# A change to a kernel

A Trainium2 kernel in Tile. Each change is traced through the code before it is run; then its result is given, and at the end why.

## The inputs

From the reference program:

~~~python
D_MODEL = 1024
BATCH = 1
SEQ = 2048
DEPTH = 1
DEC_BATCH = 8
DEC_SEQ = 4
PAST_LEN = 16384
PAGE_SIZE = 128
D_MIX = D_MODEL
GLA_HEADS = 4
GLA_DV = (D_MIX // 2) // GLA_HEADS
GLA_DK = GLA_DV // 2
GLA_KW = GLA_HEADS * GLA_DK
GLA_VW = GLA_HEADS * GLA_DV
GLA_GATE_RANK = 16
GLA_GATE_TAU = 16.0
SSD_INNER = D_MIX - GLA_VW
SSD_HEAD_DIM = 64
SSD_HEADS = SSD_INNER // SSD_HEAD_DIM
SSD_GROUPS = 2
SSD_STATE = 128
SSD_CONV = 4
SSD_CONV_CH = SSD_INNER + 2 * SSD_GROUPS * SSD_STATE
CHUNK = 64
MEM_LEN = 256
XA_HEADS = 4
XA_HEAD_DIM = D_MODEL // XA_HEADS
D_FF = -(-8 * D_MODEL // (3 * 256)) * 256
IN_SIZES = (GLA_KW, GLA_KW, GLA_VW, GLA_VW, GLA_GATE_RANK, SSD_INNER, SSD_CONV_CH, SSD_HEADS)
IN_COLS = sum(IN_SIZES)
EPS = 1e-6
kernel_name = 'hymba_gla_ssd_xmem_step'
~~~

The reference program's inputs, by name, type and shape:

~~~text
x_prompt: float32 [1, 2048, 1024]
x_sample: float32 [8, 4, 1024]
mem_prompt: float32 [1, 256, 1024]
state_gla: float32 [1, 8, 4, 64, 128]
state_ssm: float32 [1, 8, 8, 64, 128]
state_conv: float32 [1, 8, 3, 1024]
cache_mem_k: float32 [1, 8, 256, 4, 256]
cache_mem_v: float32 [1, 8, 256, 4, 256]
ln_mix_pre: float32 [1, 1024]
ln_mix_post: float32 [1, 1024]
w_in: float32 [1, 1024, 3096]
gla_gate_w2: float32 [1, 16, 256]
gla_gate_b: float32 [1, 256]
gla_norm_w: float32 [1, 128]
ssd_conv_w: float32 [1, 4, 1024]
ssd_conv_b: float32 [1, 1024]
ssd_dt_bias: float32 [1, 8]
ssd_A_log: float32 [1, 8]
ssd_D: float32 [1, 8]
ssd_norm_w: float32 [1, 512]
w_out: float32 [1, 1024, 1024]
ln_xa_pre: float32 [1, 1024]
ln_xa_post: float32 [1, 1024]
mem_norm_w: float32 [1, 1024]
w_xq: float32 [1, 1024, 1024]
w_xk: float32 [1, 1024, 1024]
w_xv: float32 [1, 1024, 1024]
w_xo: float32 [1, 1024, 1024]
ln_ffn_pre: float32 [1, 1024]
ln_ffn_post: float32 [1, 1024]
w_gate: float32 [1, 1024, 2816]
w_up: float32 [1, 1024, 2816]
w_down: float32 [1, 2816, 1024]
~~~

## The kernel

This version passes the check below. Parts that the changes do not touch are left out, as marked.

~~~python
from collections import deque
from contextlib import ExitStack
import numpy as np
import concourse.bass as bass
import concourse.tile as tile
from concourse import mybir
from concourse._compat import with_exitstack
from concourse.masks import make_identity
F32 = mybir.dt.float32
F32R = mybir.dt.float32r
I32 = mybir.dt.int32
AF = mybir.ActivationFunctionType
# ... lines 13 to 31 left out
def hymba_kernel(ctx: ExitStack, tc: tile.TileContext, a: dict, o: dict, dbg: dict | None = None):
# ... lines 33 to 51 left out
    def step(q):
        while q:
# ... lines 54 to 58 left out
    def drain(q):
        while q:
# ... lines 61 to 67 left out
    NJ = seq // 256
    mixT = tc.dram_tile([NJ, P, 2048], F32, name="mixT")
# ... lines 70 to 96 left out
        with tc.high_priority(offset=AHEAD):
# ... lines 98 to 154 left out
    def right_pool(name):
        return actx.enter_context(tc.tile_pool(name=name, bufs=1, side="right", reuse_waits="tile"))
# ... lines 157 to 344 left out
    def quad_sums(i, w):
        pa2 = late["pa2"]
        for u in range(4):
            for c in (slice(0, 256), slice(256, 512)):
# ... lines 349 to 358 left out
                for out, x, y in ((4, 2, 0), (5, 3, 4), (2, 3, 2), (1, 1, 5)):
                    d = nc.vector.tensor_tensor(t[out], t[x], t[y], op=ALU.subtract)
                    if behind is not None:
# ... lines 362 to 440 left out
    def block(b):
# ... lines 442 to 702 left out
        def chunks(first, second, tile0):
# ... lines 704 to 706 left out
            for c in range(NCH):
                if y is not None:
# ... lines 709 to 854 left out
    def sample_mixer():
      mixS, rsel, rmk = (sm2[n] for n in ("mixS", "rsel", "rmk"))
      with ExitStack() as mctx:
        def pool(name):
            return tc.tile_pool(name=name, bufs=1, side="right", reuse_waits="tile")
# ... lines 860 to 896 left out
        def ahead_of(name, shape, src, bufs=3):
# ... lines 898 to 1141 left out
        for part, name in ((sample_ssd, "sm1"), (sample_gla, "sm2")):
            with pool(name) as pm:
                yield from part()
    def residual(parts, ss, rows, xs, of=None):
        st = small.tile([P, 8], F32, name="st", bufs=2)
# ... lines 1147 to 1157 left out
    def s_proj(units, act, out, ss, gain):
# ... lines 1159 to 1168 left out
        for n in range(2):
# ... lines 1170 to 1180 left out
            if ss is not None:
# ... lines 1182 to 1185 left out
    def s_T(src, gain, scale):
# ... lines 1187 to 1191 left out
        if gain is not None:
# ... lines 1193 to 1198 left out
    def samples():
        nonlocal ps_
        yield from sample_mixer()
        with tc.tile_pool(name="ps", bufs=1, side="right", reuse_waits="tile") as ps_:
            for st in (s_mix, s_query, s_attend, s_out):
                yield from st()
    def s_mix():
        m = ps_.tile([NS, D], F32, name="s_h")
        ss = small.tile([P, 8], F32, name="s_sq", bufs=1)
        yield from s_proj(a["w_out"], sm2["mixS"], m, ss, "ln_mix_post")
# ... lines 1209 to 1220 left out
    def s_query():
        q = ps_.tile([NS, D], F32, name="s_x")
        yield from s_proj(a["w_xq"], sv["hT"], q, None, None)
# ... lines 1224 to 1293 left out
    def s_out():
        m = ps_.tile([NS, D], F32, name="s_x")
        ss = small.tile([P, 8], F32, name="s_sq", bufs=1)
        yield from s_proj(a["w_xo"], sv["oT"], m, ss, "ln_xa_post")
# ... lines 1298 to 1302 left out
    pf, praw, pst = (ctx.enter_context(tc.tile_pool(name=n, bufs=1, reuse_waits="tile")) for n in ("pf", "praw", "pst"))
# ... lines 1304 to 1307 left out
    pg = pd = samp2 = s_f = pxb = rw = pg2 = None
# ... lines 1309 to 1321 left out
    xp = tc.dram_tile([7, NJ, P, 512], F32, name="xp")
    xq = tc.dram_tile([NJ, P, 2048], F32, name="xq")
    pT = tc.dram_tile([NJ, P, 2048], F32, name="pT")
    aT = tc.dram_tile([NJ, P, 2, NU, 2, P], F32, name="aT")
    wT = tc.dram_tile([4, P, NU, 512], F32, name="wT")
    yp = tc.dram_tile([NJ, P, 2048], F32, name="yp")
    BLOCKS = [list(range(j, min(j + 4, NJ))) for j in range(0, NJ, 4)]
# ... lines 1329 to 1332 left out
        return pst.tile([P, 1024], F32, name="st", bufs=3)
    chain, seen = {}, [None]
    def pin(loose=False):
# ... lines 1336 to 1338 left out
        while k and traced[k - 1] is not seen[0]:
# ... lines 1340 to 1441 left out
    class Pieces:
# ... lines 1443 to 1447 left out
                self.load()
        def load(self, room=stage):
            n = self.n + len(self.q)
            if n < len(self.flat):
                self.q.append((*self.flat[n][2](room()), room is stage))
        def larger(self):
            if self.n == len(self.flat):
                return
            i, end, _ = self.flat[self.n]
            if i not in self.at:
                k = made[0] % 7
                if k in inside and inside[k] not in spent:
                    return
                made[0] += 1
                inside[k] = self.k, i
                r = room(k)
                if self.wide:
                    e = room4(k)
                    self.at[i] = [r[:, c * 1024:(c + 1) * 1024] for c in range(2)], [r[:, 2048:3072], e]
                else:
                    self.at[i] = r[:, 0:RW], r[:, RW:2 * RW]
            v, at, again = self.q.popleft()
            hi, lo = (at(r) for r in self.at[i])
            nc.scalar.activation(hi, v, AF.Copy)
            self.n += 1
            def smaller():
                nc.vector.tensor_tensor(lo, v, f(hi), op=ALU.subtract)
                if end:
                    self.full.add(i)
                if again:
                    self.load()
            self.lo = smaller
        def smaller(self):
            if self.lo:
                self.lo()
                self.lo = None
        def step(self):
            self.larger()
            self.smaller()
        def done(self):
            return self.n == len(self.flat)
        def moving(self, i, k):
            if self.wide:
                return [r[k // 2][:, k % 2 * 512:(k % 2 + 1) * 512] for r in self.at[i]]
            return [r[:, k * self.w:(k + 1) * self.w] for r in self.at[i]]
    def pieces_w(k, w, t, u0, n):
        wd = lambda h, e: w[h, u0:u0 + n, :, e * 512:(e + 1) * 512].rearrange("u p c -> p u c")
        ts = lambda i: t[i][:, u0:u0 + n]
        srcs = [wd(0, 0), wd(0, 1), ts(1), ts(0), ts(2), wd(1, 1), ts(3)]
        def part(i, k0, k1):
            def load(t):
                v = t[:, 0:(k1 - k0) * 512]
                nc.sync.dma_start(out=v.rearrange("p (k c) -> p k c", c=512), in_=srcs[i][:, k0:k1])
                return v, lambda r: r[k0 // 2] if n == 4 else r[:, k0 * 512:k1 * 512]
            return load
        cuts = [(0, 2), (2, n)] if n > 2 else [(0, n)]
        return Pieces(k, [[part(i, *c) for c in cuts] for i in range(7)], 512, 3, n == 4)
    def pieces_g(k, blk):
        js = BLOCKS[blk]
        def part(i, k0):
            def load(t):
                nc.sync.dma_start(out=t.rearrange("p (j c) -> p j c", c=256),
                                  in_=xp[i, js[0]:js[0] + 4][:, :, k0 * P:(k0 + 2) * P].rearrange("j p c -> p j c"))
                return t.rearrange("p (j k c) -> p k j c", k=2, c=P), lambda r: r[k0 // 2].rearrange("p (k j c) -> p k j c", k=2, c=P)
            return load
        return Pieces(k, [[part(i, 0), part(i, 2)] for i in range(7)], 512, 3, True)
    gain = {}
    later = []
    filling = [False]
    def gain_row(pool, src):
        gain[src] = pool.tile([P, D], F32, name="ga")
        nc.sync.dma_start(out=gain[src], in_=a[src].broadcast_to([P, D]))
    def rows(j, m):
        return slice((2 * j + m) * P, (2 * j + m + 1) * P)
    def add_rows(t, src):
        nc.gpsimd.dma_start(out=t, in_=src, accum_op=ALU.add)
    def rstd_rows(ss):
        st = small.tile([P, 8], F32, name="sq3", bufs=4)
        nc.vector.tensor_tensor(st[:, 0:1], ss[:, 0:1], ss[:, 1:2], op=ALU.add)
        return rstd_of(st[:, 0:1], "rs", D)
# ... lines 1528 to 1534 stand in the diff
        for _ in range(n):
            yield
    def quads(j, post, squares):
        y, ss, both = {}, {}, {}
        def ev(name, ps):
            m, n = divmod(AT[KEEP.get(name, name)], 2)
            if m not in y:
                y[m] = px.tile([P, D], F32, name="y", bufs=5)
                if squares:
                    ss[m] = small.tile([P, 8], F32, name="sq2", bufs=8)
            t = half(y[m])[n]
            if name in KEEP or name == "C21":
                nc.scalar.copy(t, ps)
            else:
                nc.vector.tensor_tensor(t, ps, t, op=ALU.add)
            if name in KEEP:
                return
            if squares:
                later.append(lambda: nc.scalar.activation(mxt(), t, AF.Square, accum_out=ss[m][:, n:n + 1]))
            if name in ("C12", "C21"):
                posts.append(post(j, m, y[m], ss.get(m), both))
        return ev
    def turned(u, by=None):
        ps = [mxt(), mxt()]
        for kt in range(KT):
            nc.tensor.transpose(ps[kt // 4][:, kt % 4 * P:(kt % 4 + 1) * P], u[:, kt * P:(kt + 1) * P], ident)
        for n in range(2):
            d = half(u)[n]
            if by is None:
                nc.scalar.copy(d, ps[n])
            elif n == 0:
                for kk in range(4):
                    nc.scalar.activation(d[:, kk * P:(kk + 1) * P], ps[n][:, kk * P:(kk + 1) * P], AF.Copy, scale=by[:, kk:kk + 1])
            else:
                nc.vector.tensor_tensor(d.rearrange("p (k t) -> p k t", t=P), ps[n].rearrange("p (k t) -> p k t", t=P),
                                        by[:, 4:8].unsqueeze(2).broadcast_to([P, 4, P]), op=ALU.mult)
    def after_rows(j, m, y, ss, ga, x):
        yield
        if x is not None:
            u = row_u(j)
            nc.sync.dma_start(out=u, in_=x[rows(j, m)])
# ... lines 1576 to 1597 stand in the diff
        yield
        rs = rstd_rows(s2)
        yield
        if x is None:
            u = row_u(j)
        nc.scalar.activation(u, y, AF.Copy, scale=rs[:, 0:1])
        yield
        return u
    def after_mix(j, m, y, ss, _):
        u = yield from after_rows(j, m, y, ss, "ln_mix_post", a["x"])
        yield
        turned(u)
        yield
        nc.gpsimd.dma_start(out=xq[j][:, m * D:(m + 1) * D], in_=u)
    def after_scores(j, m, y, *_):
        yv = y.rearrange("p (h m) -> p h m", m=MEM)
        sm = small.tile([P, 8], F32, name="sm")
        nm = small.tile([P, 8], F32, name="nm")
        yield
        nc.vector.tensor_reduce(nm[:, 0:4], yv, axis=mybir.AxisListType.X, op=ALU.max, negate=True)
        for h0 in (0, 2):
            yield
            for hd in (h0, h0 + 1):
                nc.scalar.activation(yv[:, hd], yv[:, hd], AF.Exp, bias=nm[:, hd:hd + 1], accum_out=sm[:, hd:hd + 1])
        yield
        nc.vector.reciprocal(sm[:, 0:4], sm[:, 0:4])
        u = row_u(j)
        for hd in (1, 3, 0, 2):
            t = u[:, hd * MEM:(hd + 1) * MEM]
            if hd % 2:
                nc.vector.tensor_scalar(t, yv[:, hd], sm[:, hd:hd + 1], None, op0=ALU.mult)
            else:
                nc.scalar.activation(t, yv[:, hd], AF.Copy, scale=sm[:, hd:hd + 1])
        yield
        yield
        turned(u)
        yield
        nc.gpsimd.dma_start(out=pT[j][:, m * D:(m + 1) * D], in_=u)
    def after_values(j, m, y, ss, both):
        u = yield from after_rows(j, m, y, ss, "ln_xa_post", None)
        yield
        turned(u, gff)
        both[m] = u
        yield
        def put(i, t, at):
            nc.gpsimd.dma_start(out=xp[i, j], in_=t[:, at * 512:(at + 1) * 512])
        if m == 0:
            put(1, u, 1)
            put(0, u, 0)
            return
        put(5, u, 1)
        t, b1 = stage() if j < 3 else row_u(4) if j < 5 else y, both[0]
        for _ in sums(512, b1, u, t):
            put(3, t, 0)
            put(2, t, 1)
# ... lines 1653 to 1659 stand in the diff
            if i not in sg:
                sg[i] = pg.tile([P, 512], F32, name="sg", bufs=4)
            t = sg[i]
            if name in KEEP:
                nc.scalar.copy(t, ps)
            elif name == "C21":
                nc.scalar.activation(t, ps, AF.Silu)
            else:
                nc.vector.tensor_tensor(t, ps, t, op=ALU.add)
                later.append(lambda: nc.scalar.activation(t, t, AF.Silu))
        return ev
    def evac_up(sg, blk, u):
        t3 = {}
        j0 = BLOCKS[blk][0]
        def ev(name, ps):
            if name in KEEP:
                two[0] += 1
                t = t3[KEEP[name]] = (pg2 if pg2 and two[0] % 4 < 2 else pg).tile([P, 512], F32, name="t", bufs=2)
                nc.scalar.copy(t, ps)
                return
            i = AT[name]
            if name != "C21":
                t = t3[name]
                nc.vector.tensor_tensor(t, ps, t, op=ALU.add)
                nc.vector.tensor_tensor(t, t, sg[i], op=ALU.mult)
            else:
                t = sg[i]
                nc.vector.tensor_tensor(t, ps, t, op=ALU.mult)
            nc.gpsimd.dma_start(out=aT[j0:j0 + 4, :, i % 2, u, i // 2].rearrange("j p c -> p j c"), in_=t.rearrange("p (j c) -> p j c", c=P))
        return ev
    held_s, EARLY, two = [], 4, [0]
    def sample_up(n):
        _, (u, m), _ = work[n]
        for h, raw in enumerate(units[n].raw):
            v = raw.rearrange("p (c k t) -> p c k t", c=2, t=P)
            for kt in range(4):
                nc.tensor.matmul(held_s[2][32 * kt:32 * kt + 32, m * 256:(m + 1) * 256], lhsT=sm2["xsT"][:, 4 * h + kt], rhs=v[:, :, kt],
                                 start=h == 0, stop=h == 1, tile_position=(0, 32 * kt))
        if m:
            posts.append(sample_feature(u))
    def sample_feature(u):
        ps, pt = held_s[2:]
        t = rw.tile([P, 512], F32, name="sf")[:NS]
        yield
        nc.vector.tensor_copy(t, ps[0:32])
        yield
        for g in range(1, 4):
            nc.vector.tensor_tensor(t, ps[32 * g:32 * g + 32], t, op=ALU.add)
            yield
        nc.scalar.activation(t[:, 0:256], t[:, 0:256], AF.Silu)
        yield
        nc.vector.tensor_tensor(t[:, 0:256], t[:, 0:256], t[:, 256:512], op=ALU.mult)
        yield
        for c in range(2):
            nc.tensor.transpose(pt[:, c * NS:(c + 1) * NS], t[:, c * P:(c + 1) * P], ident[:NS, :NS])
        yield
        nc.vector.tensor_copy(s_f[:, 2 * u:2 * u + 2], pt[:, 0:2 * NS].rearrange("p (c t) -> p c t", t=NS))
        there[0] = u + 1
    def after_down(j, m, y, ss):
        yield
        rs = rstd_rows(ss)
        yield
        scaled(y, rs, gain["ln_ffn_post"])
        yield
        nc.gpsimd.dma_start(out=o["y"][rows(j, m)], in_=y, accum_op=ALU.add)
    def after_last(j, m, y, ss, h):
        hy, ga = half(y), half(gain["ln_ffn_post"])
        if m == 0:
            nc.vector.tensor_tensor(hy[0], hy[0], ga[0], op=ALU.mult)
            yield
            nc.vector.tensor_tensor(hy[1], hy[1], ga[1], op=ALU.mult)
        else:
            nc.scalar.activation(mxt(), hy[0], AF.Square, accum_out=ss[:, 0:1])
            nc.vector.tensor_tensor(hy[0], hy[0], ga[0], op=ALU.mult)
        rs = rstd_rows(ss)
        for n in (1, 0):
            nc.vector.scalar_tensor_tensor(hy[n], hy[n], rs[:, 0:1], half(h)[n], op0=ALU.mult, op1=ALU.add)
            nc.sync.dma_start(out=o["y"][rows(j, m), n * 512:(n + 1) * 512], in_=hy[n])
    def evac_d(p, j, y, h, top, stays):
        final = p == len(PARTS) - 1
        ss = [small.tile([P, 8], F32, name="sq2", bufs=8) for _ in range(2)] if final else None
        def ev(name, ps):
# ... lines 1742 to 1754 left out
            elif final and not (h and name == "C21"):
                later.append(lambda: nc.scalar.activation(mxt(), t, AF.Square, accum_out=ss[m][:, n:n + 1]))
            if name in ("C12", "C21"):
                if h:
                    posts.append(after_last(j, m, y[m], ss[m], h[m]))
                elif final:
                    posts.append(after_down(j, m, y[m], ss[m]))
                elif not stays:
                    nc.gpsimd.dma_start(out=yp[j][:, m * D:(m + 1) * D], in_=y[m], **(dict(accum_op=ALU.add) if p and not top else {}))
        return ev
    def samples_down():
        ss = small.tile([P, 8], F32, name="s_sq", bufs=1)
        for i, us in enumerate(range(u, min(u + 2, NU)) for u in range(0, NU, 2)):
            while i >= EARLY and pd is None:
# ... lines 1769 to 1776 left out
            yield from pause(3)
            while us[-1] >= there[0]:
# ... lines 1779 to 1782 left out
            there[1] = i + 1
# ... lines 1784 to 1802 left out
    passes = [(kind, 0, list(range(NJ))) for kind in "osv"]
    passes += [("g", b, [(u, m) for u in range(NU) for m in range(2)]) for b in range(len(BLOCKS))]
    passes += [("d", p, list(range(NJ))[::-1 if p % 2 else 1]) for p in range(len(PARTS))]
# ... lines 1806 to 1826 left out
    def enter(k):
        nonlocal pg, pd, pxb
# ... lines 1829 to 1839 left out
        if kind == "g":
            if i == 0:
                bctx.close()
                pxb = None
# ... lines 1844 to 1849 left out
        if kind == "d" and i == 0:
            while there[1] < EARLY:
# ... lines 1852 to 1871 left out
    def before_loads(k):
# ... lines 1873 to 1876 left out
        elif i == 0:
# ... lines 1878 to 1912 left out
    for what in "sFsFsLFsFsFUsUFsUFsUPPFPPs":
        if what == "F":
            step(ends)
        elif what == "s":
            step(side)
        elif what == "L":
# ... lines 1919 to 1922 left out
        elif what == "U":
# ... lines 1924 to 1927 left out
    assert next(side[0], None) is None and len(side) == 1
# ... lines 1929 to 1937 left out
    px = xctx.enter_context(tc.tile_pool(name="px", bufs=1, side="right", reuse_waits="tile"))
    bctx = xctx.enter_context(ExitStack())
    pxb = bctx.enter_context(tc.tile_pool(name="pxb", bufs=1, side="right", reuse_waits="tile"))
    for _ in range(3):
        now.step()
    evs, banks, held, ys = {}, {}, {}, {}
# ... lines 1944 to 1947 left out
    for e, (n, i) in enumerate(order):
        k, g, left = work[n]
        kind, b, gs = passes[k]
        if i == 0:
# ... lines 1952 to 1962 left out
            elif kind == "d":
# ... lines 1964 to 1993 left out
        while i not in held[n].full:
# ... lines 1995 to 2004 left out
        filling[0] = p is not None
# ... lines 2006 to 2014 left out
        if kind == "d" or not coming and now.done() and (k != XG or samp2):
            due[1] += rate[1]
            while due[1] >= 10:
# ... lines 2018 to 2021 left out
        while due[0] >= 10:
# ... lines 2023 to 2025 left out
        if samp2 is None and k == XG and not posts:
            leave_attention()
    while posts:
# ... lines 2029 to 2086 left out
def kernel(**inputs):
    import concourse.bacc as _bacc
    from concourse.bass_utils import run_bass_kernel_spmd as _run
# ... lines 2090 to 2104 left out
~~~

## The check

Each version is built for the chip and then run in the instruction-level simulator with its race detector on. The run must end, and the outputs must be finite and agree with the reference within bounds. A version can fail by a data race, a semaphore race, a deadlock, NaN or inf, wrong values, a read of memory that it has not written, or a refusal by the build. The simulator fills memory that was never written with NaN and refuses most reads of bytes that still belong to an earlier tile. Tile gives a tile its slot at its first write; tiles of one tag take their slots in the order in which the code first writes them, while other ready work may be reordered; a deadlock over slots is found when the kernel is built.

## Change 1, to the kernel above

~~~diff
--- before.py
+++ after.py
@@ -1528,7 +1528,7 @@
     def scaled(y, rs, ga):
         nc.vector.scalar_tensor_tensor(y, y, rs[:, 0:1], ga, op0=ALU.mult, op1=ALU.mult)
     def row_u(j):
-        if j % 2 or pxb is None:
+        if j % 2 or j + 2 >= NJ:
             return px.tile([P, D], F32, name="u", bufs=2)
         return pxb.tile([P, D], F32, name="u", bufs=3)
     def pause(n):
@@ -1576,22 +1576,25 @@
         elif j + 2 >= NJ:
             while filling[0]:
                 yield
-            yield from pause(7 * (j + 1 == NJ) + 2 * m)
+            yield from pause(4 * (j + 1 == NJ) + 2 * m)
         yield
         rs = rstd_rows(ss)
         yield
         scaled(y, rs, gain[ga])
         if x is None:
             if j + 1 == NJ:
-                yield from pause(8)
+                yield from pause(3)
             add_rows(y, hX[rows(j, m)])
-            yield from pause(6)
+            yield from pause(6 if j + 2 < NJ else 4)
         else:
             yield
             nc.vector.tensor_tensor(y, y, u, op=ALU.add)
         nc.gpsimd.dma_start(out=(hX if x is not None or j + 1 == NJ else o["y"])[rows(j, m)], in_=y)
         if x is not None:
             yield
+        elif j + 2 >= NJ:
+            while turned_rows[0] < j:
+                yield
         s2 = small.tile([P, 8], F32, name="ss")
         for n in range(2):
             nc.scalar.activation(mxt(), half(y)[n], AF.Square, accum_out=s2[:, n:n + 1])
@@ -1653,7 +1656,8 @@
             yield
         put(6, b1, 1)
         put(4, u, 0)
-    there = [0, 0]
+        turned_rows[0] = j + 1
+    there, turned_rows = [0, 0], [0]
     def evac_gate(sg):
         def ev(name, ps):
             i = AT[KEEP.get(name, name)]
~~~

### Trace

1. The diff, in order.
- `row_u(j)`: the choice between tag `u` in `px` (2 slots of [128, 1024] F32) and tag `u` in `pxb` (3 slots) no longer tests `pxb is None`. It now tests `j + 2 >= NJ`.
- `after_rows`, the branch for late j: `pause(7 * (j + 1 == NJ) + 2 * m)` becomes `pause(4 * ... + 2 * m)`.
- `after_rows`, `x is None`: `pause(8)` becomes `pause(3)`. The pause after `add_rows` stays 6 for j < 6 and becomes 4 for j = 6, 7.
- `after_rows`: with `x is None` and j >= 6, a new loop yields while `turned_rows[0] < j`.
- `after_values`: the end of the m = 1 path sets `turned_rows[0] = j + 1`. `turned_rows` is created beside `there`.

2. Sizes. SEQ = 2048 gives `NJ = seq // 256` = 8. The passes "o", "s" and "v" run j = 0..7, and `BLOCKS` is [0..3], [4..7]. The new `row_u` maps j = 0, 2, 4 to `pxb` and j = 1, 3, 5, 6, 7 to `px`. Only j = 6 moves in the passes where `pxb` is open. No slot count or shape changes, so no pool grows.

3. Names. Can `turned_rows` be read before it exists? `after_rows` is a generator and reads it only when resumed in a values post. Those posts are appended by `quads` evacuations in the unit loop, far below `there, turned_rows = [0, 0], [0]`. `after_values` assigns an item, not the name, so no local variable shadows the list. `there` keeps its two entries, which `sample_feature` and `samples_down` use. This closes.

4. Does the `elif` bind to the right branch? It follows `if x is not None: yield`. `after_mix` passes `a["x"]`, takes the first branch and never waits on `turned_rows`. `after_values` passes None, and reaches the loop for j = 6, 7. The scores pass does not call `after_rows`. So a count that is still zero in "o" or "s" blocks nothing.

5. Can the new loop spin for ever at trace time?
- j = 0, m = 0: `put(1, ...)`, `put(0, ...)`, return, count unchanged. j = 0, m = 1: after `put(4, u, 0)` the count is 1.
- j = 5, m = 1: the count becomes 6.
- j = 6, m = 0 and m = 1: both need 6. The m = 1 post is not waiting for its own result.
- j = 6, m = 1 ends: the count becomes 7. j = 7, both halves: both need 7.

Every wait names a strictly earlier j, whose m = 1 post was appended earlier. In a head-first queue the earlier post has already finished and the loop falls through. If posts are advanced in turn, the earlier one still advances. The stepper's body is left out, but nothing in the wait graph points forwards, so there is no circular wait among the posts.

6. Slots of `px` tag `u` in the values pass. j = 5 holds two tiles: b1 for m = 0 until `put(6, b1, 1)`, and u for m = 1 until `put(4, u, 0)`. Then j = 6 wants two, and two slots exist. `u = row_u(6)` stands after the new loop, so its first write, `nc.scalar.activation(u, y, AF.Copy, ...)`, is traced after both tiles of j = 5 have had all their accessors traced. The same holds for j = 7 against j = 6. The ring order is 5/0, 5/1, 6/0, 6/1, 7/0, 7/1, each waiting only on work traced before it. The scratch tile `t` is `y` for j >= 5, so no third `u` is requested there. This place closes firmly.

7. Slots of `pxb` tag `u` in the values pass. j = 4 takes two tiles plus `row_u(4)` as scratch for m = 1, which is three of three. j = 3 takes its pair in `px` and one scratch in `pxb`; its last `put(2, t, 1)` is traced inside its own post. At j = 4 the scratch reuses a slot whose users are already traced. The literal 4 still means `pxb` under the new test. This closes.

8. Could `pxb` be None when j < 6 asks for it? The old test tolerated that; the new one would raise on `pxb.tile`. `pxb = None` is set in `enter` for kind "g", i == 0, and the unit at which this is called lies in left-out lines. The posts for j <= 5 keep their pauses, and the late-j branch with `while filling[0]` concerns only j = 6, 7, the ones that outlast the filling of the next pass. The printed lines do not show an early close. The suspicion stays open but small.

9. The opposite risk is a `pxb` tile of j = 6 still in use by a suspended post when `bctx.close()` runs. The shorter pauses could have brought j = 6 forward into that window. The new mapping puts j = 6 in `px`, which outlives `bctx`, so this hazard is removed.

10. The mix pass, where j = 6 now shares `px` with j = 5 and has no guard. The first write of u is `nc.sync.dma_start(out=u, in_=x[rows(j, m)])`. It needs the tile of j = 5 with the same m to be released, whose last accessor is the `xq` store. Is there a cycle? By data, that store depends on `turned(u)` of j = 5, on its `mxt()` tiles and on nothing of j = 6. A cycle could come from a `mxt()` tile of j = 6 written in code order before one of j = 5, which requires the posts of two j to be interleaved. `step(q)` is a short `while q:` body whose lines are left out. With head-first stepping, j = 5 is fully traced before j = 6 starts, and the load merely waits. The same reasoning covers the scores pass, where `u` is first written after the softmax sums.

11. `y` slots, tag `y`, bufs = 5. A wait in j = 7 keeps its two y tiles alive while j = 6 uses its two, four in all. The waiter in j = 7 needs only j = 6's own post, and that allocates no y: for j = 6 `t` is the existing y. This closes.

12. Data order under the shorter pauses. `add_rows(y, hX[...])` is an accumulating DMA on y after `scaled`. The Trainium skill's DMA page warns that nothing holds the bytes of an accumulate between its read and its write, so a semaphore wait must separate other accesses. `pause` emits no instruction; it shifts only trace position. The DVE write of y, the accumulate, the store to `hX` or `o["y"]` and the later Square reads all name the same tile, and the framework derives their waits. Cutting 8 to 3 or 6 to 4 removes no edge.

13. DRAM consumers. `pieces_g` reads `xp[i, js[0]:js[0] + 4]`, so block 1 needs the `put` calls of j = 4..7 traced first. The pauses before them became shorter, and the new loop adds no trips when each post finishes before the next starts. For j = 7 the residual sits in `hX` until the last pass, as before. Values and summation order are unchanged.

14. Weighing. No arithmetic, shape or engine choice changes. The riskiest new access is the write of j = 6's `u` into a `px` slot just used by j = 5. In the values pass it is closed by `while turned_rows[0] < j: yield`, and in the other passes by posts being traced one after another. What remains is a slot deadlock in the mix or scores pass if posts interleave, and a None pool if `enter` closes `pxb` early. Neither is shown by the printed lines. The forecast is a pass.

Verdict before the run: it passes the check (chance of passing: 77 in 100).

### Result

The version passed the check. It also gave the right result on a Trainium2 chip.

## Why change 1 passed

A near version deadlocked:

~~~text
DeadlockException: Deadlock detected!
Tile u_13244 (needed by I-13245, InstActivation from kernel.py::1603) is waiting for a slot of tag 'u' (without tag= or offset=, a tile's tag is its name) of pool 'px' (bufs=2); all of that tag's slots are held by u_13063, u_13165.
Tile st_13282 (needed by I-13283, InstDMACopy from kernel.py::1509) is waiting for a slot of tag 'st' (without tag= or offset=, a tile's tag is its name) of pool 'pst' (bufs=3); all of that tag's slots are held by st_13174, st_13206, st_13247.
If the tiles on a line above must be live at the same time, raise bufs= for their tag or give some of them another tag.
  line 2100, in kernel: with tile.TileContext(nc) as tc:
~~~

From that version to this one:

~~~diff
--- before.py
+++ after.py
@@ -1593,4 +1593,7 @@
         if x is not None:
             yield
+        elif j + 2 >= NJ:
+            while turned_rows[0] < j:
+                yield
         s2 = small.tile([P, 8], F32, name="ss")
         for n in range(2):
@@ -1654,5 +1657,6 @@
         put(6, b1, 1)
         put(4, u, 0)
-    there = [0, 0]
+        turned_rows[0] = j + 1
+    there, turned_rows = [0, 0], [0]
     def evac_gate(sg):
         def ev(name, ps):
~~~

The weak place is `row_u(6)` in the values pass. The new test `j + 2 >= NJ` sends it to tag `u` of `px`, two slots, which j = 5 also fills. In `after_values` the m = 0 tile lives on as `b1` until `put(6, b1, 1)`, and the m = 1 tile until `put(4, u, 0)`. The line that keeps it right is `while turned_rows[0] < j:`: j = 6 takes no tile before j = 5 has traced both puts, and j = 7 waits for j = 6 likewise.

The near version lacks that loop and the assignment. Its message names an InstActivation whose line counts out to `nc.scalar.activation(u, y, AF.Copy, scale=rs[:, 0:1])`, waiting on u_13063 and u_13165, likely the pair of an earlier j. The other line counts out to the load in `pieces_g`, waiting on three `st` tiles. Those are read by `nc.scalar.activation(hi, v, AF.Copy)`, likely behind the blocked activation in the issue order that `pin()` fixes on ScalarE, while the work that releases `u` was, as the repair suggests, traced later still. The rule is inferred from the message, the code and the repair: a slot's next first write must not precede, in traced order, work that its holders' release needs, where that work is held behind the write by data or by an issue order fixed as `pin()` does.

The trace in hindsight. The forecast was right; steps 5 and 6 decided it.

Step 13, "The pauses before them became shorter", said of j = 4..7, is false: j = 4 and 5 keep `pause(6)` and never had the other two; only j = 6 and 7 change.

Steps 10 and 14 rested on left-out lines: "posts being traced one after another". The near deadlock speaks against it: in strict order both tiles of j = 5 would be fully traced before j = 6. Interleaving is likely, and step 5 allowed for it. What protects the mix pass is therefore not pinned.

The result settles the doubt in step 8 about `pxb` being None, and that of a slot deadlock in the mix or scores pass.

To carry over. When a change moves a tile to a tag with fewer slots inside generators stepped by a queue, find each holder's last traced use and the line that keeps the next first write behind it. Do not rely on the queue finishing its entries in order when its stepper is not printed.
